# A change to a kernel

A Trainium2 kernel in Tile. Each change is traced through the code before it is run; then its result is given, and at the end why.

## The inputs

From the reference program:

~~~python
D_MODEL = 1024
BATCH = 1
SEQ = 512
DEPTH = 2
GRID_W = 64
CTX_LEN = 256
EPS = 1e-6
NEG_INF = -1e30
ROPE_THETA = 10000.0
Q_BLOCK = 128
DA_HEADS = 4
DA_HEAD_DIM = 64
DA_QK_WIDTH = DA_HEADS * 2 * DA_HEAD_DIM
DA_V_WIDTH = DA_HEADS * 2 * DA_HEAD_DIM
ROPE_AXIS = DA_HEAD_DIM // 2
ROPE_HALF = ROPE_AXIS // 2
SG_CHUNK = 128
SG_GROUPS = 4
SG_WIDTH = 512
SG_GROUP_DIM = SG_WIDTH // SG_GROUPS
NA_HEADS = 8
NA_HEAD_DIM = 64
NA_WIDTH = NA_HEADS * NA_HEAD_DIM
NA_ROWS_MAX = 8
NA_COLS = 16
N_BRANCH = 3
BRANCH_WIDTH = 512
OFF_KA = 0
OFF_VA = OFF_KA + DA_QK_WIDTH
OFF_KC = OFF_VA + DA_V_WIDTH
OFF_VC = OFF_KC + NA_WIDTH
KV_COLS = OFF_VC + NA_WIDTH
OFF_QA = KV_COLS
OFF_QC = OFF_QA + DA_QK_WIDTH
OFF_ZB = OFF_QC + NA_WIDTH
OFF_GATE = OFF_ZB + 2 * SG_WIDTH
IN_COLS = OFF_GATE + N_BRANCH * D_MODEL
N_GROUPS = 4
EXPERTS_PER_GROUP = 8
N_EXPERTS = N_GROUPS * EXPERTS_PER_GROUP
TOP_K = 2
D_EXPERT = 512
MOE_BLOCK = 128
~~~

The reference program's inputs, by name, type and shape:

~~~text
x: float32 [1, 512, 1024]
c: float32 [1, 1024]
ctx: float32 [1, 256, 1024]
c_ctx: float32 [1024]
w_ada: float32 [2, 1024, 6144]
b_ada: float32 [2, 6144]
g_norm_mix: float32 [2, 1024]
g_norm_ffn: float32 [2, 1024]
w_in: float32 [2, 1024, 7168]
da_lambda: float32 [2, 4, 64]
da_subln_g: float32 [2, 128]
sg_ln_g: float32 [2, 512]
sg_ln_b: float32 [2, 512]
sg_w: float32 [2, 4, 128, 128]
sg_b: float32 [2, 4, 128]
na_rpb: float32 [2, 8, 15, 31]
w_branch: float32 [2, 3, 512, 1024]
w_out: float32 [2, 1024, 1024]
moe_w_group: float32 [2, 1024, 4]
moe_b_group: float32 [2, 4]
moe_w_router: float32 [2, 1024, 32]
moe_b_router: float32 [2, 32]
moe_w_gate: float32 [2, 32, 1024, 512]
moe_w_up: float32 [2, 32, 1024, 512]
moe_w_down: float32 [2, 32, 512, 1024]
g_final: float32 [1024]
~~~

## The kernel

This version passes the check below. Parts that the changes do not touch are left out, as marked.

~~~python
import math
from contextlib import ExitStack
import numpy as np
import concourse.bass as bass
import concourse.tile as tile
from concourse import mybir
from concourse.bass import ds
from concourse._compat import with_exitstack
F32 = mybir.dt.float32
F32R = mybir.dt.float32r
BF = mybir.dt.bfloat16
I32 = mybir.dt.int32
# ... lines 13 to 17 left out
D = 1024
KC = 8
# ... lines 20 to 29 left out
class Weave:
    def __init__(self, **rings):
        self.ops, self.rings = [], {k: [0.0] * n for k, n in rings.items()}
    def step(self, segs, fn, after=(), take=None, give=None):
# ... lines 34 to 36 left out
    def run(self):
        n = len(self.ops)
        weight = [0.0] * n
        for i in reversed(range(n)):
            weight[i] += min(sum(c + 0.2 for _, c in w) for w in self.ops[i][0])
# ... lines 42 to 44 left out
        while todo:
# ... lines 46 to 66 left out
            i, (t, _, marks, k, _) = a[2], a[3]
# ... lines 68 to 78 left out
def backbone(ctx: ExitStack, tc: tile.TileContext, a, out, dbg=None):
# ... lines 80 to 148 left out
    def rownorm(pool, x, o, more=None):
        if more is None:
            more = pool.tile([128, 3], F32, tag="rn", name="rn", bufs=4)
            jk = pool.tile([128, D], F32, tag="jk", name="jk", bufs=1)
            S.activation(jk, x, AF.Square, accum_out=more[:, 0:1])
# ... lines 154 to 170 left out
    def mixer(l, comb):
        last = l == 1
        TT = TL if last else T0
        NT = TT // 128
        st = ExitStack()
        wp = st.enter_context(tc.tile_pool(name=f"w{l}", bufs=3, side=SIDE[l][0], reuse_waits="tile"))
# ... lines 177 to 191 left out
        seq = [("in", u) for u in (0, 1, 2, 3, 6, 4, 5)]
        for k in sum(plan, []):
            if k not in seq:
                seq.append(k)
        NU1 = len(seq)
        seq += [("in", u) for u in range(16, 28)] + [("out", n) for n in range(4)]
        queues = ([], [])
        for i in range(len(seq)):
            queues[0 if NU1 <= i < NU1 + 12 else (i + 1) % 2 if i < NU1 else (i - NU1 + 1) % 2].append(i)
        raw, ready, at, pool2, gone = {}, {}, {"n": 0}, {}, set()
        pre = set()
        if comb:
            raw.update(enumerate(comb.nxt))
            pre.update(raw)
        def pump(most=2):
            todo = []
            for j, q in enumerate(queues):
                n = sum(1 for i in q if i in raw)
                if n < len(q) and (n == 0 or q[n - 1] in gone or q[n - 1] in pre) and (j == 0 or q[n] < NU1 or ad["done"] == len(adq)):
                    todo.append((q[n], j))
            for i, j in sorted(todo)[:most]:
                k = seq[i]
                src = a["w_" + k[0]][l, k[1]]
                raw[i] = wp.tile([128, KC, 256], F32, tag=f"wr{j}", name="wr", bufs=1)
                SP.dma_start(raw[i], src)
        def wsplit(i, most=2, way=0):
            while most and i not in gone:
                if i not in pre:
                    pump()
                pool = pool2["p"] if seq[i] in (("out", 2), ("out", 3)) else wp
                first = i not in ready
                if first:
                    ready[i] = (pool.tile([128, KC, 256], F32R, tag="wh", name="wh", bufs=2),
                                pool.tile([128, KC, 256], F32R, tag="wl", name="wl", bufs=2))
                c = slice(0, 4) if first else slice(4, KC)
                split(ready[i][0][:, c], ready[i][1][:, c], raw[i][:, c], (V, G)[way])
                most -= 1
                if not first:
                    gone.add(i)
                    if i not in pre:
                        pump()
        def unit(*want):
            i = at["n"]
            assert seq[i] == want, (seq[i], want)
            at["n"] += 1
            wsplit(i)
            return ready[i]
        def ahead():
            if at["n"] in raw:
                wsplit(at["n"], 1)
        adq = [(l, x) for x in range(16, 48)] + ([] if last else [(1, x) for x in range(16)])
        ad = {"loaded": 0, "done": 0}
        ns = 1 if last else 2
        def adstart(pq):
            t = wp.tile([128, KC, 256], F32, tag="wr1", name="wr", bufs=1)
            c = t.rearrange("p k c -> p (k c)")[:, :ns * D].rearrange("p (s d) -> p s d", s=ns)
            SP.dma_start(c, a["crow"][:ns].rearrange("(o s) d -> o s d", o=1).to_broadcast([128, ns, D]))
            ad["c"] = pq.tile([128, ns, D], F32, name="crow")
            for s in range(ns):
                S.activation(ad["c"][:, s], c[:, s], AF.Silu)
            ad["t"] = wp.tile([128, KC, 256], F32, tag="wr1", name="wr", bufs=1).rearrange("p k c -> p (k c)")
        def adload(upto):
            for i in range(ad["loaded"], min(upto, len(adq))):
                al, x = adq[i]
                SP.dma_start(ad["t"][:, i % 2 * D:(i % 2 + 1) * D], a["w_adaT"][al, x])
                ad["loaded"] += 1
        def adstep():
            i = ad["done"]
            if i == len(adq):
                return
            adload(i + 2)
            al, x = adq[i]
            for s in range(ns):
                jk = ad["jk"]([128, D], BF)
                V.scalar_tensor_tensor(jk, ad["t"][:, i % 2 * D:(i % 2 + 1) * D], 1.0, ad["c"][:, s], op0=ALU.mult,
                                       op1=ALU.mult, accum_out=modT[al][:, s, x:x + 1])
            ad["done"] += 1
            if i == 31:
                ad["mr"] = adrows()
                next(ad["mr"])
# ... lines 272 to 285 stand in the diff
        def scales(k0, k1):
            V.tensor_scalar_add(mA[:, :, k0:k1], mod[:, :, 8 + k0:8 + k1], 1.0)
            for s in range(2):
                V.tensor_mul(mA[:, s, k0:k1], mA[:, s, k0:k1], vecs[:, l, k0:k1])
        def turn(k, s):
            tiles = (range(4), range(4, 6))[s]
            ps = nps.tile([128, 512], F32, tag="nt", name="nt", bufs=4)
            for i, nt in enumerate(tiles):
                PE.transpose(ps[:, i * 128:(i + 1) * 128], xr[nt // 3][:, nt % 3, k * 128:(k + 1) * 128], ident)
            return ps
        def modulate(k, s, ps):
            n = (TL, TC)[s]
            c = slice(s * TL, s * TL + n)
            t = nm.tile([128, TL], F32, tag="t", name="xn", bufs=4)
            S.activation(t[:, :n], ps[:, :n], AF.Identity, bias=mod[:, s, k:k + 1], scale=mA[:, s, k:k + 1])
            V.tensor_copy(xk(xh, k, c), t[:, :n])
            V.tensor_sub(xk(xl, k, c), t[:, :n], xk(xh, k, c).bitcast(F32))
        def xk(x, k, c):
            return x[k // 4][:, k % 4, c]
        def proj_w(w, sub, lo, n, tag="pj"):
            ps = pp.tile([128, 512], F32, tag=tag, name="pj", bufs=2)
            wh, wl = w
            c = slice(sub * 128, sub * 128 + 128)
            mm3(ps[:, :n], [(wh[:, k, c], wl[:, k, c], xk(xh, k, slice(lo, lo + n)), xk(xl, k, slice(lo, lo + n)))
                             for k in range(KC)])
            return ps
        def proj_x(w, nt):
            ps = pp.tile([128, 512], F32, tag="pj", name="pjx", bufs=2)
            wh, wl = w
            c = slice(nt * 128, nt * 128 + 128)
            mm3(ps[:, :256], [(xk(xh, k, c), xk(xl, k, c), wh[:, k, :], wl[:, k, :]) for k in range(KC)])
            return ps
        vn = {"n": 0}
        def vtile(shape, name):
            vn["n"] += 1
            return bt(SV[(vn["n"] - 1) % 2], shape, F32, name)
        part = {}
        def ada(n, half, w):
            w = w.rearrange("p k c -> p (k c)").rearrange("p (k c) -> p k c", k=4)
            ps = pp.tile([128, 512], F32, tag="pj", name="adaps", bufs=2)
            for k in range(4):
                for g in range(4):
                    PE.matmul(ps[32 * g:32 * g + 32, :128], cpad[:, 4 * half + k, :], w[:, k, g * 128:(g + 1) * 128],
                              start=(k == 0), stop=(k == 3), tile_position=(0, 32 * g))
            if half == 0:
                part[0] = nm.tile([128, 128], F32, tag="row", name="row", bufs=1)
                V.tensor_copy(part[0], ps[:, :128])
            else:
                V.tensor_add(part[0], part[0], ps[:, :128])
                ps = pp.tile([128, 512], F32, tag="pj", name="adat", bufs=2)
                PE.transpose(ps[:, :128], part[0], ident)
                V.tensor_add(mod[:, :, 4 * n:4 * n + 4], ps[:, :128].rearrange("p (g s) -> p s g", g=4)[:, 0:2, :],
                             bada[:, 0:1, 4 * n:4 * n + 4].to_broadcast([128, 2, 4]))
        if l == 0:
            xr = [bt(i, [128, 3, D], F32, "x0") for i in SV]
            for nt in range(6):
                SP.dma_start(xr[nt // 3][:, nt % 3, :], a["x"][nt * 128:(nt + 1) * 128, :])
            pump(1)
            raws = []
            for n in (0, 2, 1, 3):
                for half in range(2):
                    t = nm.tile([128, KC, 256], F32, tag="ada", name="adw", bufs=8)
                    SP.dma_start(t, a["w_ada"][n, half])
                    raws.append((n, half, t))
            for nt in range(6):
                x = xr[nt // 3][:, nt % 3, :]
                rownorm(nm, x, x)
            wsplit(0)
            xh = [bt(i, [128, 4, T0], F32R, "xh") for i in SH]
            xl = [bt(i, [128, 4, T0], F32R, "xl") for i in SL]
            for k0 in (0, 4):
                ps = [turn(k, 0) for k in range(k0, k0 + 4)]
                for n, half, t in raws[k0:k0 + 4]:
                    ada(n, half, t)
                scales(k0, k0 + 4)
                for k in range(k0, k0 + 4):
                    modulate(k, 0, ps[k - k0])
        else:
            xh = [bt(i, [128, 4, T0], F32R, "xh") for i in SH]
            xl = [bt(i, [128, 4, T0], F32R, "xl") for i in SL]
# ... lines 366 to 371 left out
        def first_units(comb):
# ... lines 373 to 396 left out
            def high(nt, g):
                t, hi, _ = part(nt, g)
# ... lines 399 to 515 left out
        def proj_v(u, nm):
# ... lines 517 to 520 left out
            for nt in range(6):
# ... lines 522 to 524 left out
                yield
                S.copy(v[:, nt, (u % 2) * 256:(u % 2 + 1) * 256], ps[:, :256])
                yield
# ... lines 528 to 538 left out
        def pair(u, i, da, res):
# ... lines 540 to 544 left out
            yield
            put(K[:, 0, :TL], K[:, 1, :TL], rope(ps) if da else ps, da)
            ahead()
            yield
            ps = proj_w(w, 0, TL, TC)
            yield
            put(K[:, 0, TL:], K[:, 1, TL:], ps[:, :TC], False)
            ahead()
            yield
            ps = proj_w(w, 1, 0, TL)
            yield
# ... lines 556 to 563 left out
            yield
            if not last:
                ps = proj_w(w, 1, TL, TC)
                yield
                for m, r in enumerate(rows_):
                    put(q[r, m, 0, TL:], q[r, m, 1, TL:], ps[r, :TC], False)
                yield
            res.append((K, q))
        def sg_part():
            for n in (4, 5, 0, 1, 2, 3)[6 - NT:]:
# ... lines 574 to 588 left out
                yield
# ... lines 590 to 666 left out
        def na_units(hp):
            box = {}
            def make(j):
# ... lines 670 to 678 left out
                def A1():
# ... lines 680 to 682 left out
                    for m in range(2):
                        x = NS["p"].tile([128, 512], F32, tag="S", name="S", bufs=3)
                        s.append(x.rearrange("p (b k) -> p b k", b=nb))
                        for c, segs_, _ in blocks:
# ... lines 687 to 717 left out
                def AV():
# ... lines 719 to 722 left out
                    for b, (c, _, vts) in enumerate(blocks):
# ... lines 724 to 769 left out
        for x, _ in enumerate(work(("in", 6))):
            if x % 2:
                next(sg)
        for _ in sg:
            pass
        for u in (4, 5):
            for _ in work(("in", u)):
                pass
        T_pool = pps.enter_context(tc.tile_pool(name=f"tp{l}", bufs=1, space=PSUM, reuse_waits="tile"))
        s_pool = pps.enter_context(ExitStack())
        S_pool = s_pool.enter_context(tc.tile_pool(name=f"sp{l}", bufs=1, space=PSUM, reuse_waits="tile"))
        NS = {}
        units = []
        first = []
        for i in range(8):
            first.append(len(units))
            units += da_units(i) if i < 4 else na_units(i - 4)
        first.append(len(units))
        def cost(k, x):
            if k[1] in (10, 11):
                return 2.6
            return (5.2, 2.6, 5.2, 2.6)[x]
        def held(k):
            r = 0.0
            for j, da, na_ in ((k, (1.9, 0.7), (1.3, 1.3)), (k - 2, (2.0, 0.7), (1.5, 1.5)), (k - 3, (0.2, 0.2), (0, 0))):
                if 0 <= j < nu:
                    d = j < first[4]
                    ctx_ = (j % NT >= 4) if d else ((j - first[4]) % (4 if last else 5) >= 4)
                    r += (da if d else na_)[ctx_]
            return r
        gens, count = {}, {}
        for k in sum(plan, []):
            count[k] = count.get(k, 0) + 1
        seen = {}
        nu = len(units)
        after = []
        def flush():
            while after:
                key = after.pop()
                next(gens[key], None)
                if count[key] == 0:
                    next(gens[key], None)
        pc, goal, mean, w = [], 0.0, 0.0, -1
        for k in range(nu):
            if w < 0 or (w < 7 and k + 1 == first[w + 1]):
                flush()
                assert not pc
                w += 1
                for key in plan[w]:
                    if key not in gens:
                        gens[key] = work(key)
                    x = seen.get(key, 0)
                    seen[key] = x + 1
                    pc.append((key, cost(key, x)))
                end = first[w + 1] - 2 if w < 7 else nu - 1
                mean = (sum(c for _, c in pc) + sum(held(j) for j in range(k, end + 1))) / (end + 1 - k)
                goal = 0.0
            goal += mean - held(k)
            if k == first[3]:
                bias_load(0)
            if k == first[4]:
                s_pool.close()
                NS["p"] = s_pool.enter_context(tc.tile_pool(name=f"sn{l}", bufs=1, space=PSUM, reuse_waits="tile"))
            def fill(most):
                nonlocal goal
                if most == 1:
                    flush()
                while pc and most and (0.5 * pc[0][1] <= goal or k == end):
                    key, c = pc.pop(0)
                    flush()
                    next(gens[key])
                    count[key] -= 1
                    goal -= c
                    most -= 1
                    after.append(key)
            slot(units, k, fill)
            if k == first[4] + 1:
                bias_load(1)
                bias_load(2)
            if k == first[5] - 1:
                bias_load(3)
        flush()
        assert not pc
        for k in range(nu, nu + 3):
            slot(units, k, lambda most: None)
        pps.close()
        p1s.close()
        p2s = ExitStack()
# ... lines 858 to 863 stand in the diff
        def pw(lw, kk, rhs, rl):
            for o, n in segs:
                ps = pp.tile([128, 512], F32, tag="pg", name="pg", bufs=4)
                mm3(ps[:, :n], [(lw[0](k), lw[1](k), rhs(k, o, n), rl(k, o, n)) for k in range(kk)])
                yield o, n, ps
        braw = {}
        blist = [(i, cp) for i in (1, 0, 2) for cp in range(4)]
        def bpre(x):
            if x < len(blist) and x not in braw:
                i, cp = blist[x]
                t = p2.tile([128, 4, 256], F32, tag="br", name="br", bufs=2)
                SP.dma_start(t, a["w_branch"][l, i, cp])
                braw[x] = t
        yn = {"n": 0}
        def ytile(dt, name):
            yn["n"] += 1
            j = (yn["n"] - 1) % 4
            if j in (1, 2):
                return bt(SV[j - 1], [128, 4, TT], dt, name)
            return p2.tile([128, 4, TT], dt, tag=f"y{j}", name=name)
        yr = {}
        def yload(i):
            yr["t"] = ytile(F32, "yr")
            SP.dma_start(yr["t"][:, :, :TT], yd[l][i][:, :, :TT])
        def msplit(k):
            hi, lo, x = mh[k // 4][:, k % 4, :TT], ml[k // 4][:, k % 4, :TT], mt[:, k, :TT]
            S.copy(hi, x)
            (G if k in (2, 4, 6) else V).tensor_sub(lo, x, hi.bitcast(F32))
        for bi, i in enumerate((1, 0, 2)):
            if bi == 0:
                yload(i)
                bpre(0)
                bpre(1)
                pump()
                adstart(pp)
            yh = ytile(F32R, "yh")
            yl = ytile(F32R, "yl")
            for k in range(4):
                split(yh[:, k, :TT], yl[:, k, :TT], yr["t"][:, k, :TT])
            for cp in range(4):
                x = bi * 4 + cp
                w = unit("in", 16 + x)
                bpre(x)
                bpre(x + 1)
                if cp == 1 and bi < 2:
                    yload((0, 2)[bi])
                br = braw.pop(x)
                bh = p2.tile([128, 4, 256], F32R, tag="bh", name="bh", bufs=2)
                bl = p2.tile([128, 4, 256], F32R, tag="bl", name="bl", bufs=2)
                split(bh, bl, br)
                for sub in range(2):
                    ahead()
                    c = slice(sub * 128, sub * 128 + 128)
                    ch = cp * 2 + sub
                    sg = p2.tile([128, TT], F32, tag="sg", name="sg", bufs=2)
                    if mt is None:
                        mt = p2.tile([128, KC, TT], F32, name="mt")
                    for o, n, ps in pw((lambda k: w[0][:, k, c], lambda k: w[1][:, k, c]), KC,
                                       lambda k, o, n: xk(xh, k, slice(o, o + n)), lambda k, o, n: xk(xl, k, slice(o, o + n))):
                        S.activation(sg[:, o:o + n], ps[:, :n], AF.Sigmoid)
                        if ch:
                            adstep()
                    if x == 11 and sub:
                        mh = [bt(i, [128, 4, T0], F32R, "mh") for i in SH]
                        ml = [bt(i, [128, 4, T0], F32R, "ml") for i in SL]
                        for k in range(KC - 1):
                            msplit(k)
                    for o, n, ps in pw((lambda k: bh[:, k, c], lambda k: bl[:, k, c]), 4,
                                       lambda k, o, n: yh[:, k, o:o + n], lambda k, o, n: yl[:, k, o:o + n]):
                        if bi == 0:
                            V.tensor_mul(mt[:, ch, o:o + n], ps[:, :n], sg[:, o:o + n])
                        else:
                            V.tensor_mul(sg[:, o:o + n], ps[:, :n], sg[:, o:o + n])
# ... lines 937 to 943 stand in the diff
                    for i in range(2)]
        wout = outs(0)
        msplit(KC - 1)
        p2s.close()
        ts = ExitStack()
        wo = ts.enter_context(tc.tile_pool(name=f"wo{l}", bufs=1, side="left", reuse_waits="tile"))
        pool2["p"] = wo
        rp = ts.enter_context(tc.tile_pool(name=f"r{l}", bufs=1, side="left", reuse_waits="tile"))
        rqs = ExitStack()
        rq = rqs.enter_context(tc.tile_pool(name=f"rq{l}", bufs=1, space=PSUM, reuse_waits="tile"))
        pp = ts.enter_context(tc.tile_pool(name=f"rps{l}", bufs=1, space=PSUM, reuse_waits="tile"))
        hs = [bt(i, [128, 3, D], F32, "hr") for i in SV]
        rw = rp.tile([128, KC, 36], F32, name="rw")
        route = Router(l, NT, rq)
        rv = {}
        def row(kind, s):
            if (kind, s) not in rv:
                rv[kind, s] = rp.tile([128, D], F32, tag=f"row{kind}", name=f"row{kind}", bufs=(NT + 3) // 4)
                row_bc(rv[kind, s], rows(l, kind)[s], SP if kind else S)
            return rv[kind, s]
        for nt in range(NT):
            if nt < (NT + 3) // 4:
                row(0, nt)
            SP.dma_start(hs[nt // 3][:, nt % 3, :], (a["x"] if l == 0 else hnext)[nt * 128:(nt + 1) * 128, :])
        S.dma_start(rw, a["rw"][:, l])
        for kind in (2, 1):
            for s in range((NT + 3) // 4):
                row(kind, s)
        st8 = [rp.tile([128, 5], F32, name=f"st{nt}") for nt in range(NT)]
        xnr = {}
        def post(n, nt, ps):
            s = nt // 4
            c = slice(n * 512, n * 512 + 512)
            h = hs[nt // 3][:, nt % 3, :]
            st_ = st8[nt]
            t = rp.tile([128, 512], F32, tag="ot", name="ot", bufs=2)
            if n:
                x = xnr[nt] = rp.tile([128, D], F32, tag="xn", name="xn", bufs=2)
                V.tensor_mul(x[:, :512], h[:, :512], row(2, s)[:, :512])
            V.tensor_mul(t, ps, row(0, s)[:, c])
            V.tensor_add(h[:, c], h[:, c], t)
            S.activation(t, h[:, c], AF.Square, accum_out=st_[:, 3 + n:4 + n])
            if n:
                V.tensor_mul(x[:, c], h[:, c], row(2, s)[:, c])
                V.tensor_add(st_[:, 0:1], st_[:, 3:4], st_[:, 4:5])
                r = rownorm(None, None, None, st_)
                for c in (slice(0, 512), slice(512, D)):
                    V.scalar_tensor_tensor(x[:, c], x[:, c], r, row(1, s)[:, c], op0=ALU.mult, op1=ALU.add)
                S.dma_start(xs[l][nt * 128:(nt + 1) * 128, :], x)
                if nt >= 4:
                    G.dma_start(hctx[(nt - 4) * 128:(nt - 3) * 128, :], h)
        xts = {}
        def turn_(nt):
            x = xnr.pop(nt)
            xt = xts[nt] = rp.tile([128, KC, 128], F32, tag="xt", name="xt", bufs=1)
            for g in range(2):
                tr = pp.tile([128, 512], F32, tag="tr", name="tr", bufs=2)
                for i in range(4):
                    k = 4 * g + i
                    PE.transpose(tr[:, i * 128:(i + 1) * 128], x[:, k * 128:(k + 1) * 128], ident)
                (V.tensor_copy, S.copy)[g](xt[:, 4 * g:4 * g + 4, :].rearrange("p a b -> p (a b)"), tr)
        def logits(nt):
            xt = xts.pop(nt)
            for k in range(KC):
                PE.matmul(route.lps[:, nt, :], xt[:, k, :], rw[:, k, :], start=(k == 0), stop=(k == KC - 1))
        for n in range(2):
            w = outs(n) if n else wout
            def part(nt, ps, ks):
                c = slice(nt * 128, nt * 128 + 128)
                for k in ks:
                    if n and nt and k == 6:
                        turn_(nt - 1)
                    rh, rl = w[k // 4][0][:, k % 4, :], w[k // 4][1][:, k % 4, :]
                    PE.matmul(ps, xk(mh, k, c), rh, start=(k == 0), stop=False)
                    PE.matmul(ps, xk(mh, k, c), rl, start=False, stop=False)
                    PE.matmul(ps, xk(ml, k, c), rh, start=False, stop=(k == KC - 1))
            def pout():
                return pp.tile([128, 512], F32, tag="po", name="po", bufs=2)
            if n == 0:
                pss = [pout(), pout()]
# ... lines 1024 to 1046 left out
        def tile(self, shape, dt, name=None):
            n = int(np.prod(shape[1:]))
            w = (n + 1) // 2 if dt == BF else n
            v = self.t[:shape[0], self.o:self.o + w]
            self.o += w
            assert self.o <= self.t.shape[1]
            v = v if dt == F32 else v.bitcast(dt)[:, :n]
            d = "abcd"[:len(shape) - 1]
            return v.rearrange(f"p ({' '.join(d)}) -> p {' '.join(d)}", **{x: y for x, y in zip(d, shape[1:])})
    class Router:
# ... lines 1057 to 1080 left out
        def slots(self, rp, oh, pk, out):
# ... lines 1082 to 1084 left out
            for j, c in ((1, num1), (2, num2)):
                for k in range(2):
                    V.tensor_mul(bo[:, j, k], oh[:, k], self.bc(c[:, k, :NT], n))
                yield
# ... lines 1089 to 1093 left out
            yield
# ... lines 1095 to 1098 left out
        def choose(self):
# ... lines 1100 to 1140 left out
            for _ in self.slots(rp, self.OH, pk, self.ips):
# ... lines 1142 to 1164 left out
        def further(self, rp):
# ... lines 1166 to 1174 left out
            yield
# ... lines 1176 to 1183 left out
            yield
# ... lines 1185 to 1195 left out
            yield
# ... lines 1197 to 1203 left out
            yield
# ... lines 1205 to 1209 left out
            yield
# ... lines 1211 to 1217 left out
            yield
            yield from self.slots(rp, oh, lambda: pk, ips)
            yield
# ... lines 1221 to 1223 left out
    def moe(l, hs, route):
        last = l == 1
        TT = TL if last else T0
# ... lines 1227 to 1291 left out
        bh, bl = [bt(i, [128, 3072], F32R, "mt") for i in SL]
# ... lines 1293 to 1378 left out
        if not last:
            nxt = [raw_tile("en").rearrange("p (k c) -> p k c", k=KC) for _ in range(2)]
# ... lines 1381 to 1407 left out
        class Combine:
            def __init__(self):
                self.rn, self.dg, self.done = {}, {}, set()
# ... lines 1411 to 1417 left out
            def pre(self, nt):
                y = y2[nt]
                self.done.add(nt)
                S.activation(y[:, 1, :], y[:, 1, :], AF.Copy, scale=route.topw[:, 1, nt:nt + 1])
            def add(self, nt):
                if nt not in self.done:
# ... lines 1424 to 1561 left out
~~~

## The check

Each version is built for the chip and then run in the instruction-level simulator with its race detector on. The run must end, and the outputs must be finite and agree with the reference within bounds. A version can fail by a data race, a semaphore race, a deadlock, NaN or inf, wrong values, a read of memory that it has not written, or a refusal by the build. The simulator fills memory that was never written with NaN and refuses most reads of bytes that still belong to an earlier tile. Tile gives a tile its slot at its first write; tiles of one tag take their slots in the order in which the code first writes them, while other ready work may be reordered; a deadlock over slots is found when the kernel is built.

## Change 1, to the kernel above

~~~diff
--- before.py
+++ after.py
@@ -272,14 +272,15 @@
             if i + 1 == len(adq):
                 pump()
         def adrows():
-            mr = ad["jk"]([128, 2, 32], F32)
+            mr = ad["mt"]([128, 2, 32])
             V.tensor_add(mr, mod[:, :, 16:48], bada[:, l:l + 1, 16:48].to_broadcast([128, 2, 32]))
             V.tensor_scalar_add(mr[:, :, 16:24], mr[:, :, 16:24], 1.0)
             V.tensor_mul(mr[:, :, 16:24], mr[:, :, 16:24], vecs[:, 2 + l:3 + l, :].to_broadcast([128, 2, KC]))
-            yield
+            for _ in range(3):
+                yield
             ps = ad["pt"]()
             PE.transpose(ps[:64, :128], mr.rearrange("p s c -> p (s c)"), ident)
-            mrt = ad["jk"]([64, 128], F32)
+            mrt = ad["mt"]([64, 128])
             V.tensor_copy(mrt, ps[:64, :128])
             G.dma_start(modr[l], mrt)
         mA = wp.tile([128, 2, KC], F32, name="mA", bufs=1)
@@ -858,6 +859,7 @@
         p2 = p2s.enter_context(tc.tile_pool(name=f"p2{l}", bufs=1, side="left", reuse_waits="tile"))
         pp = p2s.enter_context(tc.tile_pool(name=f"pq{l}", bufs=1, space=PSUM, reuse_waits="tile"))
         ad["jk"] = lambda s, d: p2.tile(s, d, tag="jk", name="jk", bufs=1)
+        ad["mt"] = lambda s: p2.tile(s, F32, tag=f"mr{s[0]}", name="mr", bufs=1)
         ad["pt"] = lambda: pp.tile([128, 512], F32, tag="pg", name="mrp", bufs=4)
         mt = None
         segs = ((0, TL),) if last else ((0, TL), (TL, TC))
@@ -937,7 +939,7 @@
                             V.tensor_add(mt[:, ch, o:o + n], mt[:, ch, o:o + n], sg[:, o:o + n])
                     if ch not in (0, 7):
                         adstep()
-                    if "mr" in ad and ad["done"] > 34 or ad["done"] == len(adq):
+                    if "mr" in ad:
                         next(ad["mr"], None)
         def outs(n):
             return [[x.rearrange("p a b -> p (a b)").rearrange("p (k c) -> p k c", k=4) for x in unit("out", 2 * n + i)]
~~~

### Trace

1. The hunks in order.
 - `adrows`: `mr` moves from p2 tag `jk` to `ad["mt"]([128, 2, 32])`. One `yield` becomes three. `mrt` moves from `jk` to `ad["mt"]([64, 128])`.
 - Setup of p2: `ad["mt"]` makes F32 tiles with tag `mr{s[0]}`, one buffer each, so tags `mr128` and `mr64`.
 - Branch loop: `next(ad["mr"], None)` now runs whenever `"mr" in ad`, without the test on `ad["done"]`.

2. Names and shapes. `adrows` is first called at `i == 31` in `adstep`. Every printed `adstep` call comes after `ad["mt"]` is set. The keys already in `ad` are loaded, done, c, t, jk, pt and mr, so "mt" collides with none. `[128, 2, 32]` holds 256 B per partition and `[64, 128]` holds 512 B. The local variable `mt`, the 24 KiB sum, is a separate object. All three V operations fill or update `mr` over its whole width: the first `tensor_add` covers `[128, 2, 32]`. The transpose therefore reads 64 written columns.

3. Does the generator reach its end in layer 0? Here `segs` has two entries and `adq` has 48.
 - Steps per `ch`: none at 0, three at 1 to 6, two at 7, so 20 per branch.
 - Branch 0 ends at 20. In branch 1, ch 1 to 4 give 23, 26, 29, 32.
 - The third step of ch 4 has `i = 31`: the `adstep` call reaches yield 1, and the `next` at the end of that sub reaches yield 2.
 - Ch 5 reaches yield 3. Ch 6 emits the transpose, copy and DMA.
 - Later calls meet an exhausted generator and return `None`.

4. Layer 1: `segs` has one entry and `adq` has 32. The steps are two at ch 1 to 6 and one at ch 7, so 13 per branch. After two branches the count is 26. In branch 2, ch 1, 2, 3 give 28, 30, 32. The generator starts at the end of ch 3 and that sub's `next` reaches yield 2. Ch 4 reaches yield 3 and ch 5 emits the tail. Two subs remain, so `modr[1]` is written before the loop ends. The suspicion that three yields lose the tail closes here.

5. Does `mr` capture incomplete columns? `i = 31` is the entry `(l, 47)`, the last of x 16 to 47 for this layer. Its `scalar_tensor_tensor` is emitted before `adrows()` is called. The remaining layer 0 entries go to `modT[1]`. How `mod` is bound to `modT[l]` is left out, but that line is unchanged.

6. Slots. Before, `mr` held the sole `jk` buffer while the ch 5 steps requested `jk` tiles, which had to wait for the transpose. Now `jk` serves only `adstep`, each tile written by one V instruction. `mr128` and `mr64` each have one tile per layer, because `adrows` runs once per mixer. No later tile of those tags exists, so longer life of `mr` blocks nothing.

7. PSUM: `ad["pt"]` takes a `pg` tile, one of four. `crow` is `ns * D` F32, 8 KiB or four banks in layer 0, and `pg` takes the other four. The request comes at the end of a sub, after that sub's gate tiles were read by `S.activation` and its branch tiles by V. The tile is then freed by `V.tensor_copy(mrt, ps[:64, :128])`, whose destination is a fresh slot. No cycle forms. The read is V on PSUM with an SBUF output, which is legal, and the DMA reads SBUF only.

8. Ordering of `modr[l]`. The DMA moves one sub later in layer 0 (ch 5 to ch 6) and two in layer 1 (ch 3 to ch 5). Its printed readers, through `row_bc(rv[kind, s], rows(l, kind)[s], ...)`, are emitted after `p2s.close()`, so writer before reader holds in code order. Queue position would not order them: the Trainium skill's DMA page says only the completion semaphore does. The dependency is derived from the accesses if `modr` is a tracked DRAM tensor; its allocation is left out. p2 closes with `mrt` possibly still being read by the DMA; the next left pools carry `reuse_waits="tile"`.

9. Space. Layer 0 p2: `br` 8, `y0` and `y3` 24, `bh` 8, `bl` 8, `sg` 6, `mt` 24, `jk` 2, together 80 KiB. The pool `wp`: `wr0` and `wr1` 16, `wh` and `wl` 32, together 48 KiB plus `mA`. Six 12 KiB buffers SH, SL, SV give 72 KiB. That is 200 KiB, or 204,800 B, against about 208 KiB (212,992 B). Added are 768 B. The visible constants (`ident` 512 B, `modT` 768 B, `bada`, `vecs`) come to roughly 2 KiB. Other permanent tiles are left out, so the total cannot be finished; about 6 KiB less 768 B is left for them. This is the one open risk.

10. Weighing. Both generators finish, both new tags are written whole before being read, and slot pressure falls. The riskiest new access is the delayed transpose of `mr`, closed by its private tag `mr128`. A refusal for space is possible but nothing printed shows it. The forecast is a pass.

Verdict before the run: it passes the check (chance of passing: 88 in 100).

### Result

The version passed the check.

## Why change 1 passed

A near version deadlocked:

~~~text
DeadlockException: Deadlock detected!
Tile jk_6397 (needed by I-6398, InstTensorScalarPtr from kernel.py::266) is waiting for a slot of tag 'jk' (without tag= or offset=, a tile's tag is its name) of pool 'p20' (bufs=1); all of that tag's slots are held by jk_6361.
If the tiles on a line above must be live at the same time, raise bufs= for their tag or give some of them another tag.
  line 1556, in kernel: with _tile.TileContext(nc) as tc:
~~~

From that version to this one:

~~~diff
--- before.py
+++ after.py
@@ -273,5 +273,5 @@
                 pump()
         def adrows():
-            mr = ad["jk"]([128, 2, 32], F32)
+            mr = ad["mt"]([128, 2, 32])
             V.tensor_add(mr, mod[:, :, 16:48], bada[:, l:l + 1, 16:48].to_broadcast([128, 2, 32]))
             V.tensor_scalar_add(mr[:, :, 16:24], mr[:, :, 16:24], 1.0)
@@ -281,5 +281,5 @@
             ps = ad["pt"]()
             PE.transpose(ps[:64, :128], mr.rearrange("p s c -> p (s c)"), ident)
-            mrt = ad["jk"]([64, 128], F32)
+            mrt = ad["mt"]([64, 128])
             V.tensor_copy(mrt, ps[:64, :128])
             G.dma_start(modr[l], mrt)
@@ -860,4 +860,5 @@
         pp = p2s.enter_context(tc.tile_pool(name=f"pq{l}", bufs=1, space=PSUM, reuse_waits="tile"))
         ad["jk"] = lambda s, d: p2.tile(s, d, tag="jk", name="jk", bufs=1)
+        ad["mt"] = lambda s: p2.tile(s, F32, tag=f"mr{s[0]}", name="mr", bufs=1)
         ad["pt"] = lambda: pp.tile([128, 512], F32, tag="pg", name="mrp", bufs=4)
         mt = None
~~~

The place most likely to break is the long life of `mr`. It is written when `adstep` reaches `i == 31` and is released only by `PE.transpose(ps[:64, :128], mr...)`, which three yields delay. In layer 0 that tail comes at the end of ch 6 of branch 1, after the five `adstep` calls `i` = 32 to 36 (three in ch 5, two gate steps in ch 6) and the sixth, `i` = 37. Each asks for two `jk` tiles, and `jk` has `bufs=1`.

The near version kept `mr` and `mrt` in `jk`. Its message says `jk_6397`, needed at the `scalar_tensor_tensor`, waits while `jk_6361` holds the only slot of tag `jk` of pool `p20`. The holder is likely `mr` and the waiter the step `i` = 32. `ad["mt"] = lambda s: p2.tile(s, F32, tag=f"mr{s[0]}", ...)` removes that wait: `mr128` and `mr64` are each requested once per layer, and `jk` tiles have no reader after their own instruction.

The kernel before the change also held `mr` in `jk` across ch 5. There `ad["done"] > 34` ran the tail at the end of ch 5 (35 done), before the next `unit("in", 16 + x)`. That this earlier tail kept it free of the cycle is likely; the edge that closes the cycle is not printed. The rule on slots comes from the message.

On a chip. No chip run of this version is shown, and a pass in the simulator leaves that open.

The trace in hindsight. The forecast was right. Step 6 decided it: it saw `mr` occupying the one `jk` buffer, `adstep` tiles waiting for the transpose, and private tags removing the wait. Steps 3 and 4 recount correctly: 20 steps per branch and the tail at ch 6 in layer 0, 13 per branch and the tail at ch 5 in layer 1. One sentence of step 2 is false: only the first `tensor_add` covers the whole width of `mr`, while `tensor_scalar_add` and `tensor_mul` update columns 16 to 23 of each row set. Its conclusion that all 64 columns are written before the transpose still holds, by the first `tensor_add` alone. Steps 5, 8 and 9 rested in part on left-out lines: the binding of `mod`, the allocation of `modr`, and the permanent tiles. The pass settles the space doubt for the build, and in the simulator that the values and the order of `modr[l]` hold.

To carry over. When yields delay the last read of a tile, count the requests for its tag that the code makes before that read; with `bufs=1`, a tile held across other users of the tag can deadlock, and a tag of its own removes that wait.
